# A change to a kernel

A Trainium2 kernel in raw Bass. Each change is traced through the code before it is run; then its result is given, and at the end why.

## The inputs

From the reference program:

~~~python
D_MODEL = 1024
BATCH = 1
SEQ = 1024
DEPTH = 1
D_CONV = D_MODEL
CONV_A_WIDTH = 31
D_RNN = 1536
N_RNN_HEADS = 16
RNN_HEAD_DIM = D_RNN // N_RNN_HEADS
CONV_B_WIDTH = 4
LRU_C = 8.0
D_FF = 4 * D_MODEL
EPS = 1e-6
SPLITS = (D_CONV, D_CONV, D_RNN, D_RNN, D_MODEL, D_MODEL)
D_IN = sum(SPLITS)
CHUNK = 64
GROUP_W = 512
N_GROUPS = 3
D_MIX = N_GROUPS * GROUP_W
H_A = 4
DH_A = GROUP_W // H_A
CONV_K = 4
POOL_WINDOWS = (2, 4, 8, 16)
N_POOL = len(POOL_WINDOWS)
DC_B = GROUP_W // N_POOL
H_C = 4
DH_C = GROUP_W // H_C
N_MEM = 256
_SIZES = (2 * GROUP_W, GROUP_W, GROUP_W, GROUP_W, 2 * H_A, GROUP_W, GROUP_W, GROUP_W, GROUP_W)
N_IN = sum(_SIZES)
_OFFS = tuple(int(v) for v in np.cumsum(_SIZES)[:-1])
_drawn_inputs = setup_inputs
def setup_inputs(seed=0):
    out = dict(first_inputs(seed))
    for name, value in second_inputs(seed + 1).items():
        if name != "x":
            out[name + "_2"] = value
    return out
def setup_inputs(seed=0):
    import zlib
    import numpy as np
    out = dict(_drawn_inputs(seed))
    spreads = {}
    factors = {'g_mix': 4.681,
     'conv_a_b': 3.622,
     'ln_g': 16.255,
     'ln_b': 26.858,
     'b_rg_a': 8.0,
     'b_rg_x': 8.0,
     'g_mlp': 3.041,
     'conv_b_2': 40.015,
     'mem_norm_g_2': 8.0,
     'mlstm_norm_g_2': 4.378,
     'pool_scale_2': 4.824}
    for name, (base, spread) in spreads.items():
        noise = np.random.default_rng([zlib.crc32(name.encode()), seed]).standard_normal(out[name].shape)
        drawn = base * np.exp(spread * noise) if base else spread * noise
        out[name] = __import__('jax').numpy.asarray(drawn.astype(out[name].dtype))
    for name, factor in factors.items():
        out[name] = (out[name] * factor).astype(out[name].dtype)
    return out
~~~

## The kernel

This version passes the check below. Parts that the changes do not touch are left out, as marked.

~~~python
import concourse.bass as bass
from concourse import mybir
from contextlib import ExitStack
F32 = mybir.dt.float32
F32R = mybir.dt.float32r
ALU = mybir.AluOpType
ACT = mybir.ActivationFunctionType
P = 128
HALF = 512
KB = 1024
SEQ = 1024
D = 1024
# ... lines 13 to 20 left out
NH = GROUP // HD
# ... lines 22 to 24 left out
NT = SEQ // P
DT = D // P
# ... lines 27 to 36 left out
ROWS = sum(n for _, n in PARAMS)
# ... lines 38 to 43 left out
NP, PAIR = NT // 2, 2 * P
PAD_A, PAD_B, PAD_C, PAD_U = TAPS_A - 1, TAPS_B - 1, TAPS_C - 1, 16
SCALE = float(HD) ** -0.5
class Points:
# ... lines 48 to 54 left out
    def up(self, sem, *points, by=1):
        self.count[sem] += by
        for point in points:
            assert not self.rehearsing or point not in self.known, point
            self.known[point] = (sem, self.count[sem])
        return self.sems[sem], by
    def at(self, *point):
        if self.rehearsing and point not in self.known:
            return next(iter(self.sems.values())), 0
        sem, value = self.known[point]
        return self.sems[sem], value
# ... lines 66 to 70 left out
    def wait_ge(self, sem, value):
        if self.past.get(id(sem), 0) < value:
            self.engine.wait_ge(sem, value)
            self.past[id(sem)] = value
# ... lines 75 to 83 left out
        before, self.names[i] = self.names[i], name
        return i, before
def build_program(nc, A, out):
    ctx = ExitStack()
    with ctx:
# ... lines 89 to 105 left out
        cut = lambda half: slice(half * HALF, (half + 1) * HALF)
        par = sb("par", "const", 0, [P, ROWS])
        parh = sb("parh", "const", 2048, [P, ROWS])
        ident = sb("ident", "const", 4096, [P, P])
        ones = sb("ones", "const", 4608, [P, 8])
# ... lines 111 to 121 left out
        ones_sq = sb("ones_sq", "const", 7040, [P, P])
# ... lines 123 to 128 left out
        banks = [ctx.enter_context(nc.psum_tensor(f"bank{i}", [P, HALF], F32)) for i in range(8)]
        mean_banks, sum_banks, stat_bank = banks[4:6], banks[6:8], banks[7]
        raw = [sb(f"raw{i}", "raw", 4096 * i, [P, 1024]) for i in range(2)]
        whi = [sb(f"whi{i}", "split", 8192 * i, [P, 1024], F32R) for i in range(3)]
        wlo = [sb(f"wlo{i}", "split", 8192 * i + 4096, [P, 1024], F32R) for i in range(3)]
# ... lines 134 to 136 left out
        blocks, number = [], {}
# ... lines 138 to 148 left out
        FIRST = [("xb", 0, 0), ("gb", 0, 0), ("gb", 0, 1)]
# ... lines 150 to 221 left out
        def weight_tiles(k):
            _, kt, cols = blocks[k]
            n = kt * cols
            return (raw[k % 2][:, 0:n], whi[k % 3][:, 0:n], wlo[k % 3][:, 0:n])
        def weight_views(k):
            _, kt, cols = blocks[k]
# ... lines 228 to 230 left out
        x_t = A["x_t"].rearrange("(j p) t -> p j t", p=P)
        x_in = sb("x_in", "y", 0, [P, DT, SEQ])
# ... lines 233 to 306 left out
        zc = sb("zc", "g", 12 * KB, [P, SEQ])
# ... lines 308 to 315 left out
        both = lambda p: slice(p * PAIR, (p + 1) * PAIR)
# ... lines 317 to 328 left out
        last_raw = sb("last_raw", "h", 48 * KB, [P, NH, PAIR])
        last_hi, last_lo = (sb(f"last_{n}", "h", 52 * KB + 4096 * m, [P, NH, PAIR], F32R) for m, n in enumerate(("hi", "lo")))
# ... lines 331 to 334 left out
        part = small[:, 120:120 + 2 * NT].rearrange("p (t c) -> p t c", c=2)
        flat2 = lambda t: t[:].rearrange("p h t -> p (h t)")
        out_rows = out.rearrange("b (t p) d -> p (b t) d", p=P)
# ... lines 338 to 344 stand in the diff
                    + [f"uc{j}" for j in range(KEPT)])
        signals = ["pe_done", "act_done", "dve_done", "pool_done", "w_hi_done", "w_lo_done"]
        points = Points({n: ctx.enter_context(nc.semaphore(n)) for n in signals}
                        | {f"{n}_landed": ctx.enter_context(nc.semaphore(f"{n}_landed")) for n in landings})
        up, at, now = points.up, points.at, points.now
        place = {}
        def sync(sp):
            w = Once(sp)
            loaded = [0]
            def landed(name, *point):
                return up(f"{name}_landed", *point, by=16)
            def ahead(k):
                while loaded[0] <= min(k + 1, last_block):
                    i = loaded[0]
                    loaded[0] += 1
                    pieces, kt, cols = blocks[i]
                    view = raw[i % 2][:, 0:kt * cols].rearrange("p (k c) -> p k c", k=kt)
                    if i >= 2:
                        w.wait_ge(*at("w", i - 2))
# ... lines 364 to 371 stand in the diff
                    if g:
                        w.wait_ge(*at("gate", g - 1, 2, n, 1))
                    pieces = list(gate_pieces(g, n))
                    for m, (dst, src) in enumerate(pieces):
# ... lines 376 to 384 stand in the diff
            ahead(1)
            for j in range(2, DT, 2):
                load_x(1, j)
            sp.dma_start(mask[:], A["mask"]).then_inc(*landed("mask", ("mask",)))
            ahead(number["xb", 0, 2] + 3)
            def spill(j):
                ahead(number["va", j + 2] + 1)
                w.wait_ge(*at("uc", j))
                sp.dma_start(uc_dram[j], u_in[j % 2][:, 0:SEQ]).then_inc(*landed(f"spill{j % 2}", ("spilled", j)))
# ... lines 394 to 401 left out
            for j in range(KEPT):
                w.wait_ge(*at("spilled", j))
                sp.dma_start(uc[j][:], uc_dram[j]).then_inc(*landed(f"uc{j}", ("reloaded", j)))
            ahead(number["ya", DT - 1] + 3)
            for j in range(DT):
                ahead(number["wo", j] + 2)
                for half in range(2):
# ... lines 409 to 413 left out
                    sp.dma_start(xcols[half][:], x_t[:, j, cut(half)]).then_inc(
                        *landed(f"xc{half}", ("xcols", j, half)))
            ahead(number["w1", FC - 1, DT - 1] + 2)
            w.wait_ge(*at("w1", FC - 1, DT - 1, 1))
            sp.dma_start(mem_in[:], A["mem_2"][0].rearrange("(t p) d -> p t d", p=P)).then_inc(*landed("mem", ("mem_in",)))
            w.wait_ge(*at("cleared"))
            for c0, col in ((0, Y_G), (32, Y_G + NH), (64, Y_G), (96, Y_G + NH)):
                sp.dma_start(gates_raw[:, :, c0:c0 + NH], gate_cols(col)).then_inc(
                    *landed("gates", *([("gates_in",)] if c0 == 96 else [])))
            sp.dma_start(rcnt[:], A["rcnt"]).then_inc(*landed("rcnt", ("rcnt",)))
            ahead(number["w2", FC - 1, DT - 1] + 2)
# ... lines 425 to 431 stand in the diff
            sp.dma_start(rows_dram[1], R(4)).then_inc(*landed("row_out"))
            sp.dma_start(mp_dram, mp4).then_inc(*landed("row_out", ("rows_out",)))
            w.wait_ge(*at("rows_out"))
            sp.dma_start(mprev[:].rearrange("p (h c) -> p h c", h=NH), mp_dram.partition_broadcast(P)).then_inc(
                *landed("mp", ("mprev",)))
            def load_maxima(c):
                tok = slice(c * P, (c + 1) * P)
                if c >= 2:
                    w.wait_ge(*at("den", c - 2))
                sp.dma_start(M_[c % 2][:], rows_dram[0, :, tok].partition_broadcast(P)).then_inc(*landed(f"mb{c % 2}", ("mb", c)))
            def load_floors(c):
                tok = slice(c * P, (c + 1) * P)
                if c >= 2:
                    w.wait_ge(*at("v2", c - 2))
                sp.dma_start(N_[c % 2][:], rows_dram[1, :, tok].partition_broadcast(P)).then_inc(*landed(f"nb{c % 2}", ("nb", c)))
            def store_gate(g):
                for half in range(2):
                    w.wait_ge(*at("za_gate", g, half))
                    sp.dma_start(sz_dram[g, :, cut(half)], work[0][:, cut(half)]).then_inc(*landed(f"sz_out{half}", ("sz_out", g, half)))
            def load_gate(p):
# ... lines 452 to 455 left out
                sp.dma_start(sz[:, 0:NH - 1, both(p)], sz_dram[0:NH - 1, :, both(p)].rearrange("h p t -> p h t")).then_inc(
                    *landed(f"sz_in{p}", ("sz", p)))
            def store(t):
                w.wait_ge(*at("x3", t))
                sp.dma_start(out_rows[:, t, :], x3[t % 4][:]).then_inc(*landed(f"out{t % 4}", ("stored", t)))
# ... lines 461 to 468 left out
            for c in range(NT):
# ... lines 470 to 474 left out
                if c == NH - 1:
                    w.wait_ge(*at("za", NH - 1, 1))
                    sp.dma_start(last_raw[:], w_out2[0:GROUP, 3 * PAIR:4 * PAIR].rearrange("(k p) c -> p k c", p=P)).then_inc(
                        *landed("last", ("last_raw",)))
                    sp.dma_start(grow[:], A["final_norm_g_2"].partition_broadcast(P)).then_inc(*landed("gain", ("gain",)))
# ... lines 480 to 490 left out
        def tensor(pe):
# ... lines 492 to 499 left out
            def three_products(target, left, right, start, point=None, stop=True):
# ... lines 501 to 504 left out
                if point:
                    last.then_inc(*up("pe_done", *point))
            def block_product(k, name, right, right_name, half, c=0, kt=DT, k0=0, stop=True, used=True):
                hi, lo = weight_views(k)
                b = bank(*name)
                w.wait_ge(*at("w", k))
                cs = slice(c * P, (c + 1) * P)
                for n in range(kt):
                    w.wait_ge(*at(f"{right_name}_lo", k0 + n, half))
                    point = [name] + ([("used", k)] if used else []) if n == kt - 1 else None
                    three_products(b[:], (hi[:, n, cs], lo[:, n, cs]),
# ... lines 516 to 524 left out
            def spread(column, half, name, b=None):
# ... lines 526 to 530 left out
                last.then_inc(*up("pe_done", (name, half)))
            def x_sums(half):
                b = bank("x_sums", half)
                w.wait_ge(*at("x_total", DT - 1, half))
                for q in range(4):
                    last = pe.matmul(b[:, q:q + 1], x_total[half][:, q * P:(q + 1) * P], ones[:, 0:1], start=True, stop=True)
                last.then_inc(*up("pe_done", ("x_sum", half)))
            def x_spread(half):
                w.wait_ge(*at("ident"))
                w.wait_ge(*at(f"x{half}"))
                spread(0, half, "x_scale")
# ... lines 542 to 554 stand in the diff
                rows_ = [a for a, cc in PAIRS if cc == c]
                for n in range(2):
                    w.wait_ge(*at("gate_w", g, n))
                    for half in range(2):
# ... lines 559 to 561 left out
                            last = pe.matmul(b[:], gate_w[n][:, PAIRS.index((a, c)), :], v[a][:, cut(half)], start=m == 0,
                                             stop=m == len(rows_) - 1)
                        last.then_inc(*up("pe_done", ("gate", g, c, n, half)))
# ... lines 565 to 576 stand in the diff
            for g in range(NG):
                for t in range(1 if g else 2, GT):
                    block(("gb", g, t), h, "h")
# ... lines 580 to 601 left out
            def mean_sum(half):
                w.wait_ge(*at("uc_total", DT - 1, half))
                w.wait_ge(*at("free", *sum_users[half]))
                pe.matmul(mean_banks[half][:], ones_sq[:], uc_total[:, cut(half)], start=True, stop=True).then_inc(
                    *up("pe_done", ("mean_sum", half)))
            def var_sum(half):
                w.wait_ge(*at("sq_total", DT - 1, half))
                w.wait_ge(*at("free", *sum_users[2 + half]))
                pe.matmul(sum_banks[half][:], ones_sq[:], sq_total[:, cut(half)], start=True, stop=True).then_inc(
                    *up("pe_done", ("var_sum", half)))
# ... lines 612 to 630 left out
            def x1_sum(half):
                w.wait_ge(*at("square_total", DT - 1, half))
                pe.matmul(sum_banks[half][:], ones_sq[:], squares[half][:], start=True, stop=True, skip_group_check=True).then_inc(
# ... lines 634 to 637 left out
            def stat_sums(half):
# ... lines 639 to 643 left out
                last.then_inc(*up("pe_done", ("stat", half)))
            def turn_memory(j):
# ... lines 646 to 650 left out
                turned.then_inc(*up("pe_done", ("mem_turned", j)))
            def key_block(c):
                k, b = number["kv", c], bank("kv", c)
                hi, lo = weight_views(k)
# ... lines 655 to 659 left out
            def value_block(c, value_banks):
                k = number["kv", c]
                hi, lo = weight_views(k)
# ... lines 663 to 690 left out
            def tiles_together(keys, half, right, right_name, middle=None):
                together = [bank(*key, half) for key in keys]
                for n in range(DT):
# ... lines 694 to 696 left out
                    for key, b in zip(keys, together):
                        if key == ("gates",):
# ... lines 699 to 702 left out
                            if n == DT - 1:
                                last.then_inc(*up("pe_done", (*key, half)))
                            continue
                        hi, lo = weight_views(number[key])
# ... lines 707 to 724 left out
            def pool_product(g):
                k = number["pw", g]
                hi, lo = weight_views(k)
# ... lines 728 to 742 left out
            last.then_inc(*up("pe_done", ("x_turned",)))
# ... lines 744 to 749 left out
            for g in range(NH):
                for tp in range(NT // 2):
# ... lines 752 to 757 left out
                    last.then_inc(*up("pe_done", ("scores", g, tp)))
                block(("zc", g), h3, "h3")
                for tp in range(NT // 2):
# ... lines 761 to 765 left out
                    last.then_inc(*up("pe_done", ("pt_turned", g, tp)))
                if g + 1 < NH:
                    block(("qc", g + 1), h3, "h3")
                for half in range(2):
# ... lines 770 to 774 left out
                    last.then_inc(*up("pe_done", ("read_out", g, half)))
# ... lines 776 to 779 left out
            def turn_values(g):
                w.wait_ge(*at("v_copy", g, 1))
                for half in range(2):
# ... lines 783 to 785 left out
                    last.then_inc(*up("pe_done", ("v_turned", g, half)))
# ... lines 787 to 793 left out
            def front(c):
# ... lines 795 to 799 left out
                last.then_inc(*up("pe_done", ("qk_scores", c)))
                if c < NT - 1:
# ... lines 802 to 804 left out
                    last.then_inc(*up("pe_done", ("k_turned", c)))
            def back(c):
# ... lines 807 to 818 left out
                last.then_inc(*up("pe_done", ("num", c)))
# ... lines 820 to 825 left out
                last.then_inc(*up("pe_done", ("den", c)))
# ... lines 827 to 836 left out
                last.then_inc(*up("pe_done", ("kv_chunk", c)))
            def head_var(c):
# ... lines 839 to 841 left out
                pe.matmul(b[:], mean_sq[:], flat2(D_[c % 2]), start=True, stop=True).then_inc(*up("pe_done", ("head_var", c)))
            def multiply_out(t):
                half, tok, own = t // 4, slice(t * P, (t + 1) * P), slice((t % 2) * P, (t % 2 + 1) * P)
                for m in range(2):
                    b = bank("oa", t, m)
                    w.wait_ge(*at("ya_lo", t))
                    for c in (2 * m, 2 * m + 1):
                        if c < 3:
                            k = number["oa", c]
                            w.wait_ge(*at("w", k))
                            hi, lo = weight_views(k)
                        else:
                            w.wait_ge(*at("last_lo"))
                            hi, lo = last_hi, last_lo
                        for g in range(NH):
                            three_products(b[:, (c % 2) * PAIR:(c % 2 + 1) * PAIR],
                                           (ya_hi[:, t // 2, g, own], ya_lo[:, g, tok]), (hi[:, g, :], lo[:, g, :]),
# ... lines 859 to 863 left out
                    last.then_inc(*up("pe_done", ("oa", t, m)))
# ... lines 865 to 883 left out
        def scalar(act):
            w = Once(act)
            split = [0]
            def ahead(k):
                while split[0] <= min(k, last_block):
                    i = split[0]
                    split[0] += 1
                    raw_, hi, _ = weight_tiles(i)
                    w.wait_ge(*at("raw", i))
# ... lines 893 to 898 stand in the diff
                return banks[place[name]]
            def split_hi(name, hi, source, scale=1.0):
                act.activation(hi, source, ACT.Copy, scale=scale).then_inc(*did(name))
            def root(columns, name):
# ... lines 903 to 915 stand in the diff
                for j in tiles:
                    w.wait_ge(*at("x_z", j, half))
                    w.wait_ge(*at(*FIRST[2], half))
# ... lines 919 to 934 stand in the diff
            for j in range(DT):
                x_square(j, 1)
            def xb_tile(g, t, halves=(0, 1)):
                j = g * GT + t
                for half in halves:
                    w.wait_ge(*(at("scaled", "xb", g, t, half) if ("xb", g, t) in FIRST else at("xb", g, t, half)))
# ... lines 941 to 945 left out
            def gb_tile(g, t, halves=(0, 1)):
                j = g * GT + t
                for half in halves:
                    w.wait_ge(*(at("scaled", "gb", g, t, half) if ("gb", g, t) in FIRST else at("gb", g, t, half)))
# ... lines 950 to 959 left out
                elif g:
# ... lines 961 to 1025 left out
            w.wait_ge(*at("par"))
# ... lines 1027 to 1219 left out
            def gate_rows(half):
# ... lines 1221 to 1226 left out
                for r0 in (0, 32):
                    act.activation(row[4][r0:r0 + NH, cut(half)], b[64 + r0:64 + r0 + NH, :], ACT.Copy).then_inc(
                        *did(*([("low_gates", half), ("free", "gates", half)] if r0 else [])))
            def u_tile(g, half):
                w.wait_ge(*at("u", g, half))
                w.wait_ge(*(at("pooled_lo", g - 1) if g else at("u_clear")))
                act.activation(uw[0][:, PAD_U + half * HALF:PAD_U + (half + 1) * HALF], bank("u", g, half)[:], ACT.Copy).then_inc(
# ... lines 1234 to 1261 left out
            for g in range(NH):
# ... lines 1263 to 1271 left out
                if g == 0:
                    w.wait_ge(*at("gates_sum", 1))
                    act.activation(R(2), row[1][32:32 + NH, :], ACT.Copy).then_inc(*did(("f_row",)))
# ... lines 1275 to 1282 left out
            def qc_tile(g):
                ahead(number["qc", g] + 2)
                for half in range(2):
                    w.wait_ge(*at("qc", g, half))
                    w.wait_ge(*(at("scores", g - 1, NT // 2 - 1) if g else at("yp_product", NH - 1, 1)))
                    act.activation(qc[:, cut(half)], bank("qc", g, half)[:], ACT.Copy).then_inc(
                        *did(("qc_copy", g, half), ("free", "qc", g, half)))
            qc_tile(0)
            for g in range(NH):
# ... lines 1292 to 1302 left out
                for half in range(2):
                    w.wait_ge(*at("zc", g, half))
                    w.wait_ge(*(at("zc_gate", g - 1, half) if g else at("yp_product", NH - 1, 1)))
                    act.activation(tmp2[half][:], bank("zc", g, half)[:], ACT.Tanh, scale=0.5).then_inc(*did(("zc_tanh", g, half)))
                for tp in range(NT // 2):
# ... lines 1308 to 1310 left out
                    act.activation(pt[:, :, tp * 2 * P:(tp + 1) * 2 * P], bank("pt", g, tp)[:].rearrange("p (m t) -> p m t", m=NM),
                                   ACT.Copy).then_inc(*did(("pt", g, tp), ("free", "pt", g, tp)))
# ... lines 1313 to 1323 left out
            for j in range(2 * NH):
                to = (q_all if j < NH else k_all)[:, j % NH, :]
                ahead(number["qk", j] + 2)
                for half in range(2):
                    w.wait_ge(*at("qk", j, half))
                    w.wait_ge(*(at("qk_conv", j - 1) if j else at("qk_pad")))
                    act.activation(work[0][:, PAD_C + half * HALF:PAD_C + (half + 1) * HALF], bank("qk", j, half)[:], ACT.Copy).then_inc(
# ... lines 1331 to 1334 left out
            for g in range(NH):
                ahead(number["v", g] + 2)
                for half in range(2):
# ... lines 1338 to 1342 left out
                    act.activation(work[g % 2][:, cut(half)], bank("v", g, half)[:], ACT.Copy).then_inc(
# ... lines 1344 to 1402 left out
            def split_heads(tiles):
                tok, p = slice(tiles[0] * P, (tiles[-1] + 1) * P), tiles[0] // 2
                own = slice(tiles[0] % 2 * P, (tiles[-1] % 2 + 1) * P)
                w.wait_ge(*at("heads", tiles[-1]))
                w.wait_ge(*at("za", NH - 1, 1))
                split_hi(("ya_hi", tiles[-1]), ya_hi[:, p, :, own], o_all[:, :, tok])
            def multiply_out(t):
                for m in range(2):
# ... lines 1411 to 1414 left out
                    act.activation(x3[t % 4][:, m * HALF:(m + 1) * HALF], b[:], ACT.Copy).then_inc(*did(("x3_copy", t, m)))
                    w.wait_ge(*now("act_done"))
                    act.activation(b[:], b[:], ACT.Square, accum_out=part[:, t, m:m + 1]).then_inc(
# ... lines 1418 to 1423 left out
            for c in range(NT):
# ... lines 1425 to 1427 left out
                    floors(NT - 1)
                back(c)
# ... lines 1430 to 1438 stand in the diff
                if c == 3:
                    ahead(last_block)
                if c in (6, 7):
# ... lines 1442 to 1447 stand in the diff
                    heads_root([c])
            split_heads([6])
            root(slice(0, 2), "out0")
            multiply_out(4)
            split_heads([7])
            root(slice(2, 4), "out2")
            multiply_out(5)
            root(slice(4, 6), "out4")
            multiply_out(6)
            root(slice(6, 7), "out6")
            multiply_out(7)
            root(slice(7, 8), "out7")
        def vector(dve):
            w = Once(dve)
            split = [0]
            def ahead(k):
                while split[0] <= min(k, last_block):
                    i = split[0]
                    split[0] += 1
                    raw_, hi, lo = weight_tiles(i)
                    w.wait_ge(*at("w_hi", i))
# ... lines 1469 to 1474 stand in the diff
                w.wait_ge(*now("dve_done"))
            def bank(*name):
                return banks[place[name]]
            def split_lo(name, lo, value, hi, *more):
                dve.tensor_tensor(lo, value, hi.bitcast(F32), ALU.subtract).then_inc(*did(name, *more))
            def scaled_lo(name, lo, value, scale, hi, *more):
                dve.scalar_tensor_tensor(lo, value, scale, hi.bitcast(F32), ALU.mult, ALU.subtract).then_inc(*did(name, *more))
# ... lines 1482 to 1487 left out
            dve.memset(ones[:], 1.0).then_inc(*did())
            dve.memset(ones_sq[:], 1.0).then_inc(*did(("ones",)))
# ... lines 1490 to 1493 left out
            def x_tiles(half, *tiles):
                for j in tiles:
                    w.wait_ge(*at("xg_hi", j, half))
                    scaled_lo(("xg_lo", j, half), h[1][j][:, cut(half)], x_in[:, j, cut(half)], C("g_mix", j), h[0][j][:, cut(half)])
            def x_totals(half, *tiles):
                total = x_total[half]
                for j in tiles:
                    w.wait_ge(*at("x_square", j, half))
                    own()
                    dve.tensor_tensor(total[:], x_sq[0][:] if j == 1 else total[:], x_sq[j][:], ALU.add).then_inc(
                        *did(("x_total", j, half)))
            def x_factors(half):
                columns = slice(half * 4, half * 4 + 4)
                w.wait_ge(*at("x_sum", half))
                dve.tensor_scalar(stat[:, columns], bank("x_sums", half)[:, 0:4], 1.0 / D, EPS, ALU.mult, ALU.add).then_inc(
                    *did((f"x{half}_mean",), ("free", "x_sums", half)))
# ... lines 1510 to 1518 left out
            def h_low(j, half):
                w.wait_ge(*at("h_hi", j, half))
                split_lo(("h_lo", j, half), h[1][j][:, cut(half)], x_z[j % 4][:], h[0][j][:, cut(half)])
            def h_tiles(half, *tiles):
                for j in tiles:
                    if half or j >= 4:
                        w.wait_ge(*(at("h_lo", j - 4, half) if j >= 4 else at("h_lo", j + 4, 0)))
                    dve.scalar_tensor_tensor(x_z[j % 4][:], x_in[:, j, cut(half)], C("g_mix", j), x_total[half][:], ALU.mult,
                                             ALU.mult).then_inc(*did(("x_z", j, half)))
                    if j:
# ... lines 1529 to 1546 stand in the diff
            for key in FIRST:
                scaled(key, 0)
            h_tiles(0, 0, 1)
# ... lines 1550 to 1556 left out
            for key in FIRST:
# ... lines 1558 to 1608 left out
            def taps(n):
                n *= 1.75
                while n > 0 and tap[0] < started[0]:
# ... lines 1612 to 1618 left out
                    elif s > LAST:
# ... lines 1620 to 1622 left out
                        elif s == LAST + 2:
                            dve.tensor_tensor(both_[:], both_[:], evens[:, 1:HALF + 1], ALU.subtract).then_inc(*did())
                        else:
                            dve.tensor_tensor(out_[:, 1::2], both_[:], odds[:], ALU.subtract).then_inc(*did(("uc", j)))
# ... lines 1627 to 1647 left out
            def yb_blocks(g):
                for c4 in range(4):
                    for c in range(2):
                        for half in range(2):
# ... lines 1652 to 1654 left out
                            points_ = [("yb_sum", g, j, half), ("free", "yb", g, c4, c, half)]
                            if g == 0:
                                dve.tensor_copy(to, b[:]).then_inc(*did(*points_))
                            else:
                                w.wait_ge(*at("yb_sum", g - 1, j, half))
                                dve.tensor_tensor(to, to, b[:], ALU.add).then_inc(*did(*points_))
# ... lines 1661 to 2006 left out
            def gate_sums():
# ... lines 2008 to 2010 left out
                dve.scalar_tensor_tensor(R(2), R(2), 0.0, R(3), ALU.min, ALU.subtract).then_inc(*did())
# ... lines 2012 to 2017 left out
                dve.tensor_tensor(R(0), R(0), R(3), ALU.subtract).then_inc(*did(("x_row",)))
            def gate_maxima():
                dve.memset(R(4), BIG).then_inc(*did())
                own()
                dve.memset(chunks(4)[:, :, 0:1], -BIG).then_inc(*did())
                own()
                dve.tensor_tensor_scan(R(2), R(4), R(0), -BIG, ALU.min, ALU.max).then_inc(*did())
                own()
                dve.tensor_tensor_scan(mm4, chunks(2)[:, :, P - 1], chunks(3)[:, :, P - 1], 0.0, ALU.max, ALU.add).then_inc(*did())
                dve.memset(mp4, 0.0).then_inc(*did())
                own()
                dve.tensor_copy(mp4[:, 1:NT], mm4[:, 0:NT - 1]).then_inc(*did())
                own()
                dve.tensor_tensor(chunks(1), chunks(2), mp4.unsqueeze(2).broadcast_to([NH, NT, P]), ALU.max).then_inc(*did(("m_row",)))
                own()
                dve.scalar_tensor_tensor(R(4), R(3), -1.0, R(1), ALU.mult, ALU.subtract).then_inc(*did(("nb_row",)))
            def silu2(to, scratch, b, points_):
                dve.scalar_tensor_tensor(to, scratch, 1.0, b, ALU.add, ALU.mult).then_inc(*did(*points_))
# ... lines 2036 to 2045 left out
            def pooled(g):
                window = WINDOWS[g]
                src, step, first = 0, 1, 1
                w.wait_ge(*at("u_copy", g, 1))
                own()
                while step < window:
# ... lines 2052 to 2055 left out
                    src, step = dst, step * 2
# ... lines 2057 to 2061 left out
                dve.scalar_tensor_tensor(uw[src][:, PAD_U:], uw[src][:, PAD_U:], 1.0 / window, uw[0][:, PAD_U:], ALU.mult,
                                         ALU.subtract).then_inc(*did(("pooled", g)))
# ... lines 2064 to 2071 left out
            def yp_tile(g):
                for half in range(2):
# ... lines 2074 to 2081 left out
                    split_lo(("yp_lo", g, half), yp[1][g][:, cut(half)], t[:], yp[0][g][:, cut(half)])
# ... lines 2083 to 2106 left out
            for half in range(2):
                b = bank("y1_scale", half)
                w.wait_ge(*at("y1_scale", half))
                for j in range(DT):
# ... lines 2111 to 2117 stand in the diff
                    scores = bank("scores", g, tp)[:].rearrange("p (q m) -> p q m", q=2)
                    top, total = small[:, 100 + 4 * tp:102 + 4 * tp], small[:, 102 + 4 * tp:104 + 4 * tp]
                    w.wait_ge(*at("scores", g, tp))
# ... lines 2121 to 2126 left out
                    dve.reciprocal(total, total).then_inc(*did())
                    own()
                    for q in range(2):
# ... lines 2130 to 2135 stand in the diff
                        w.wait_ge(*at("yc_product", g - 1, 1))
                    silu2(zc[:, cut(half)], tmp2[half][:], bank("zc", g, half)[:], [("zc_gate", g, half), ("free", "zc", g, half)])
                for half in range(2):
# ... lines 2139 to 2142 left out
                    dve.scalar_tensor_tensor(t[:], b[:], 0.5, zc[:, cut(half)], ALU.mult, ALU.mult).then_inc(
                        *did(("yc_product", g, half), ("free", "read_out", g, half)))
                    w.wait_ge(*at("yc_hi", g, half))
                    split_lo(("yc_lo", g, half), yc[1][g][:, cut(half)], t[:], yc[0][g][:, cut(half)])
# ... lines 2147 to 2174 left out
            def arguments(c):
# ... lines 2176 to 2178 left out
                if c < NT - 1:
                    dve.tensor_tensor(w_view[:, :, c], xc_view[:, :, c], ends_, ALU.subtract).then_inc(*did(("w_arg", c)))
                if 0 < c < NT - 1:
                    w.wait_ge(*at("mprev"))
                    dve.tensor_tensor(a_view[:, :, c], mp_view[:, :, c], ends_, ALU.subtract).then_inc(*did(("a_arg", c)))
# ... lines 2184 to 2186 left out
                dve.tensor_tensor(D_[n][:], mask[:].unsqueeze(1).broadcast_to([P, NH, P]), M_[n][:], ALU.subtract).then_inc(
# ... lines 2188 to 2238 left out
            def norm_rows(tiles):
                columns = slice(tiles[0], tiles[-1] + 1)
                w.wait_ge(*at("x3_square", tiles[-1], 1))
                dve.tensor_tensor(stat[:, columns], part[:, columns, 0], part[:, columns, 1], ALU.add).then_inc(*did())
# ... lines 2243 to 2258 left out
            def scale_heads(tiles):
                tok, p = slice(tiles[0] * P, (tiles[-1] + 1) * P), tiles[0] // 2
# ... lines 2261 to 2268 left out
            def last_head(tiles):
                tok = slice(tiles[0] * P, (tiles[-1] + 1) * P)
                view = o_all[:, NH - 1, tok]
                w.wait_ge(*at("za_gate", NH - 1, 1))
                own()
                dve.tensor_tensor(view, view, work[0][:, tok], ALU.mult).then_inc(*did(("heads", tiles[-1])))
            def low_heads(tiles):
                tok, p = slice(tiles[0] * P, (tiles[-1] + 1) * P), tiles[0] // 2
                own_ = slice(tiles[0] % 2 * P, (tiles[-1] % 2 + 1) * P)
                ov = o_all[:, :, tok]
                w.wait_ge(*at("ya_hi", tiles[-1]))
                split_lo(("ya_lo", tiles[0]), ya_lo[:, :, tok], ov, ya_hi[:, p, :, own_], *([("ya_lo", tiles[1])] if tiles[1:] else []))
# ... lines 2281 to 2287 left out
            for c in range(NT):
                back(c)
                if c == 3:
                    heads_inverse(1, 1)
# ... lines 2292 to 2300 stand in the diff
                    heads_inverse(3, 3)
                    gate_heads([2, 3])
                if c == 7:
# ... lines 2304 to 2312 left out
                    heads_inverse(c - 2, c - 1)
                if c == 6:
                    heads_inverse(4, 5)
# ... lines 2316 to 2321 stand in the diff
            heads_inverse(7, 7)
            gate_heads([7])
# ... lines 2324 to 2327 left out
        def gpsimd(pool):
            w = Once(pool)
            for n in range(2):
                pool.memset(gate_w[n][:], 0.0).then_inc(*up("pool_done", ("gate_w_clear", n)))
            w.wait_ge(*at("w1", FC - 1, DT - 1, 1))
            pool.memset(gates_raw[:], 0.0).then_inc(*up("pool_done", ("cleared",)))
# ... lines 2334 to 2342 left out
def kernel(**inputs):
# ... lines 2344 to 2349 left out
    rcnt = np.ones((P, 16 * NH), np.float32)
# ... lines 2351 to 2359 left out
    for name, a in [*inputs.items(), *constants.items()]:
        a = np.ascontiguousarray(a)
        arrays[f"in_{name}"] = a
        A[name] = nc.dram_tensor(f"in_{name}", a.shape, mybir.dt.from_np(a.dtype), kind="ExternalInput").ap()
# ... lines 2364 to 2367 left out
~~~

## The check

Each version is built for the chip and then run in the instruction-level simulator with its race detector on. The run must end, and the outputs must be finite and agree with the reference within bounds. A version can fail by a data race, a semaphore race, a deadlock, NaN or inf, wrong values, a read of memory that it has not written, or a refusal by the build. The simulator fills memory that was never written with NaN and refuses most reads of bytes that still belong to an earlier tile.

## Change 1, to the kernel above

~~~diff
--- before.py
+++ after.py
@@ -338,7 +338,7 @@
         SA_AT_SILU = [(0, 2), (0, 6), (1, 1)]
         by_half = [(j, half) for half in range(2) for j in range(DT)]
         add_keys = {"yb": GT, "ob": NH, "oc": NH}
-        landings = (["par", "gain_in"] + [f"x{half}_{j}" for half in range(2) for j in range(0, DT, 2)] + ["raw0", "raw1"]
+        landings = (["par", "gain_in"] + [f"x{half}_{j}" for half in range(2) for j in range(DT)] + ["raw0", "raw1", "first0", "first1"]
                     + ["ident", "mask", "gate0", "gate1", "xc0", "xc1", "mem", "gates", "bias", "rcnt", "row_out", "mp", "last", "gain"]
                     + [f"{n}{i}" for n in ("mb", "nb") for i in range(2)] + [f"sz_in{p}" for p in range(NP)]
                     + ["sz_out0", "sz_out1"] + [f"out{n}" for n in range(4)] + [ "spill0", "spill1"]
@@ -364,8 +364,14 @@
                     for n, ((c0, c1), src) in enumerate(pieces):
                         point = [("raw", i)] if n == len(pieces) - 1 else []
                         sp.dma_start(view[:, :, c0:c1], src).then_inc(*landed(f"raw{i % 2}", *point))
-            def load_x(half, j):
-                sp.dma_start(x_in[:, j:j + 2, cut(half)], x_t[:, j:j + 2, cut(half)]).then_inc(*landed(f"x{half}_{j}", ("x_in", j, half)))
+            def load_x(half, j, n=2):
+                points_ = [("x_in", j + m, half) for m in range(n)]
+                sp.dma_start(x_in[:, j:j + n, cut(half)], x_t[:, j:j + n, cut(half)]).then_inc(*landed(f"x{half}_{j}", *points_))
+            def load_part(i, part):
+                loaded[0] = 2
+                ks, ((_, src),) = slice(part * DT // 2, (part + 1) * DT // 2), blocks[i][0]
+                view = raw[i][:].rearrange("p (k c) -> p k c", k=DT)
+                sp.dma_start(view[:, ks, :], src[:, ks, :]).then_inc(*landed(*((f"raw{i}", ("raw", i)) if part else (f"first{i}", ("raw", i, 0)))))
             def load_gates(g):
                 for n in range(2):
                     w.wait_ge(*at("gate_w_clear", n))
@@ -376,9 +382,11 @@
                         point = [("gate_w", g, n)] if m == len(pieces) - 1 else []
                         sp.dma_start(dst, src).then_inc(*landed(f"gate{n}", *point))
             sp.dma_start(par[:, 0:DT], A["par"][:, 0:DT]).then_inc(*landed("gain_in", ("g_mix",)))
-            for j in range(0, DT, 2):
+            for j in range(4):
+                load_x(0, j, 1)
+                load_part(j % 2, j // 2)
+            for j in range(4, DT, 2):
                 load_x(0, j)
-                ahead(0)
             sp.dma_start(ident[:], A["ident"]).then_inc(*landed("ident", ("ident",)))
             sp.dma_start(par[:, DT:], A["par"][:, DT:]).then_inc(*landed("par", ("par_in",)))
             load_x(1, 0)
@@ -425,7 +433,7 @@
             sp.dma_start(bias[0:NH, 0:1], A["b_gates_2"][:, 0:NH].rearrange("l n -> n l")).then_inc(*landed("bias"))
             sp.dma_start(bias[32:32 + NH, 0:1], A["b_gates_2"][:, NH:2 * NH].rearrange("l n -> n l")).then_inc(
                 *landed("bias", ("bias",)))
-            ahead(number["zc", 0])
+            ahead(number["zc", 0] + 2)
             w.wait_ge(*at("m_row"))
             sp.dma_start(rows_dram[0], R(1)).then_inc(*landed("row_out"))
             w.wait_ge(*at("nb_row"))
@@ -542,13 +550,13 @@
             def x_blocks(keys, half, between=None, right_name="xg"):
                 together = [bank(*key, half) for key in keys]
                 for n in range(DT):
-                    if n == 2 and between:
+                    if n == 5 and between:
                         between(half)
                     w.wait_ge(*at(f"{right_name}_lo", n, half))
                     for key, b in zip(keys, together):
                         k = number[key]
                         hi, lo = weight_views(k)
-                        w.wait_ge(*at("w", k))
+                        w.wait_ge(*(at("w", k, 0) if k < 2 and n < DT // 2 else at("w", k)))
                         point = [(*key, half)] + ([("used", k)] if half else []) if n == DT - 1 else None
                         three_products(b[:], (hi[:, n, :], lo[:, n, :]), (h[0][n][:, cut(half)], h[1][n][:, cut(half)]), n == 0, point)
             def gate_tile(g, c):
@@ -565,12 +573,15 @@
             def conv_blocks(j):
                 block(("va", j), h, "h")
                 block(("ga", j), h, "h")
+            w.wait_ge(*at("ones"))
+            for _ in range(16):
+                pe.matmul(banks[7][:, 0:P], ones_sq[:], ones_sq[:], start=True, stop=True)
             x_blocks(FIRST[:2], 0)
             x_blocks(FIRST[2:], 0, x_sums)
+            x_blocks(FIRST[:1], 1)
             x_spread(0)
-            x_blocks(FIRST[:1], 1)
-            x_blocks(FIRST[1:2], 1, x_sums)
-            x_blocks(FIRST[2:], 1)
+            x_blocks(FIRST[1:2], 1)
+            x_blocks(FIRST[2:], 1, x_sums)
             x_spread(1)
             for half in range(2):
                 x_blocks([("xb", 0, t) for t in range(1, GT)], half, right_name="h")
@@ -893,6 +904,12 @@
                     if i >= 3:
                         w.wait_ge(*at("used", i - 3))
                     act.activation(hi, raw_, ACT.Copy).then_inc(*up("w_hi_done", ("w_hi", i)))
+            def first_part(i, part):
+                split[0] = 2
+                raw_, hi, _ = weight_tiles(i)
+                w.wait_ge(*(at("raw", i) if part else at("raw", i, 0)))
+                act.activation(hi[:, cut(part)], raw_[:, cut(part)], ACT.Copy).then_inc(
+                    *up("w_hi_done", ("w_hi", i) if part else ("w_hi", i, 0)))
             def did(*point):
                 return up("act_done", *point)
             def bank(*name):
@@ -903,13 +920,13 @@
                 w.wait_ge(*at(f"{name}_mean"))
                 act.activation(stat[:, columns], stat[:, columns], ACT.Sqrt).then_inc(*did((f"{name}_root",)))
             def x_square(j, half):
-                w.wait_ge(*at("x_in", j // 2 * 2, half))
+                w.wait_ge(*at("x_in", j, half))
                 if half:
                     w.wait_ge(*at("x_total", max(j, 1), 0))
                 act.activation(x_sq[j][:], x_in[:, j, cut(half)], ACT.Square).then_inc(*did(("x_square", j, half)))
             def x_tiles(half, *tiles):
                 for j in tiles:
-                    w.wait_ge(*at("x_in", j // 2 * 2, half))
+                    w.wait_ge(*at("x_in", j, half))
                     w.wait_ge(*at("g_mix"))
                     split_hi(("xg_hi", j, half), h[0][j][:, cut(half)], x_in[:, j, cut(half)], C("g_mix", j))
             def h_tiles(half, *tiles):
@@ -919,16 +936,15 @@
                     split_hi(("h_hi", j, half), h[0][j][:, cut(half)], x_z[j % 4][:])
             w.wait_ge(*at("ones"))
             act.activation(small[:, 0:8], ones[:], ACT.Sqrt).then_inc(*did(("table",)))
-            x_tiles(0, 0, 1)
-            ahead(0)
-            x_tiles(0, 2, 3)
-            ahead(1)
+            for j in range(4):
+                x_tiles(0, j)
+                first_part(j % 2, j // 2)
             x_tiles(0, 4, 5)
-            for j in range(4):
+            for j in range(3):
                 x_square(j, 0)
             x_tiles(0, 6, 7)
             ahead(2)
-            for j in range(4, DT):
+            for j in range(3, DT):
                 x_square(j, 0)
             x_tiles(1, *range(DT))
             root(slice(0, 4), "x0")
@@ -1430,9 +1446,6 @@
                 if c < NH:
                     za_tile(c)
                 else:
-                    if c == NH:
-                        w.wait_ge(*at("last_raw"))
-                        split_hi(("last_hi",), last_hi[:], last_raw[:])
                     multiply_out(c - NH)
                 if c in (3, 5):
                     split_heads([c - 3, c - 2])
@@ -1442,6 +1455,9 @@
                     split_heads([c - 2])
                 if c + 2 < NT:
                     front(c + 2)
+                if c == 3:
+                    w.wait_ge(*at("last_raw"))
+                    split_hi(("last_hi",), last_hi[:], last_raw[:])
                 if c in (1, 3, 5):
                     heads_root([c - 1, c])
                 if c in (6, 7):
@@ -1469,6 +1485,12 @@
                     if i >= 3:
                         w.wait_ge(*at("used", i - 3))
                     dve.tensor_tensor(lo, raw_, hi.bitcast(F32), ALU.subtract).then_inc(*up("w_lo_done", ("w", i)))
+            def first_part(i, part):
+                split[0] = 2
+                raw_, hi, lo = (t[:, cut(part)] for t in weight_tiles(i))
+                w.wait_ge(*(at("w_hi", i) if part else at("w_hi", i, 0)))
+                dve.tensor_tensor(lo, raw_, hi.bitcast(F32), ALU.subtract).then_inc(
+                    *up("w_lo_done", ("w", i) if part else ("w", i, 0)))
             def did(*point):
                 return up("dve_done", *point)
             def own():
@@ -1529,18 +1551,17 @@
                         h_low(j - 1, half)
                 if DT - 1 in tiles:
                     h_low(DT - 1, half)
-            x_tiles(0, 0, 1)
-            ahead(0)
-            x_tiles(0, 2, 3)
-            ahead(1)
+            for j in range(4):
+                x_tiles(0, j)
+                first_part(j % 2, j // 2)
             x_tiles(0, 4, 5)
-            x_totals(0, 1, 2, 3)
+            x_totals(0, 1, 2)
             x_tiles(0, 6, 7)
             ahead(2)
+            x_totals(0, *range(3, DT))
+            x_tiles(1, *range(DT))
             w.wait_ge(*at("par_in"))
             dve.tensor_scalar(parh[:], par[:], 0.5, None, ALU.mult).then_inc(*did(("par",)))
-            x_totals(0, 4, 5, 6, 7)
-            x_tiles(1, *range(DT))
             x_factors(0)
             x_totals(1, *range(1, DT))
             x_scale(0)
@@ -2111,7 +2132,6 @@
                     dve.scalar_tensor_tensor(y1[j][:, cut(half)], x1[j][:, cut(half)], C("g_final", j), b[:], ALU.mult,
                                              ALU.mult).then_inc(*did(("y1_start", j, half), *([("free", "y1_scale", half)] if j == DT - 1 else [])))
             add_blocks("ob", "y1_start")
-            gate_maxima()
             for g in range(NH):
                 ahead(number["qc", g] + 2)
                 for tp in range(NT // 2):
@@ -2130,6 +2150,8 @@
                         dve.tensor_scalar(pr[tp][:, q, :], pr[tp][:, q, :], total[:, q:q + 1], None, ALU.mult).then_inc(
                             *did(*([("pr", g, tp)] if q else [])))
                 ahead(number["zc", g] + 2)
+                if g == 0:
+                    gate_maxima()
                 for half in range(2):
                     w.wait_ge(*at("zc_tanh", g, half))
                     if g:
@@ -2292,9 +2314,6 @@
                     scale_heads([0, 1])
                 if c < NH:
                     za_tile(c)
-                elif c == NH:
-                    w.wait_ge(*at("last_hi"))
-                    split_lo(("last_lo",), last_lo[:], last_raw[:], last_hi[:])
                 if c == 3:
                     last_head([0, 1])
                 if c == 5:
@@ -2316,6 +2335,9 @@
                     gate_heads([4])
                 if c + 2 < NT:
                     weights(c + 2)
+                if c == 3:
+                    w.wait_ge(*at("last_hi"))
+                    split_lo(("last_lo",), last_lo[:], last_raw[:], last_hi[:])
             heads_inverse(6, 6)
             gate_heads([6])
             norm_rows([0, 1])
~~~

### Trace

1. Hunks in order.
 - `landings`: ten more DMA semaphores (`x{half}_{j}` for every j, `first0`, `first1`).
 - `load_x` gains a width `n`. `load_part` loads half of block 0 or 1 into `raw[i]`. The SP opening interleaves both.
 - SP `ahead(number["zc", 0])` gains `+ 2`.
 - PE: `between` moves from n == 2 to n == 5, waits on `("w", k, 0)` appear, 16 extra matmuls go into `banks[7]`, and the first blocks, sums and spreads are reordered.
 - ACT: `first_part`, per-tile `x_in` waits, a new opening order. `last_hi` moves from c == 4 to the end of c == 3.
 - DVE: `first_part`, a new opening order, `parh` later. `gate_maxima()` moves into g == 0. `last_lo` moves to the end of c == 3.

2. Semaphore count. Signals give 6. The landings give 2 + 16 + 4 + 14 + 4 + 4 + 2 + 4 + 2, plus KEPT, which is at most 8 by `DT`. That is near 66, against the 256 per core that the Trainium skill's overview gives. No shortage.

3. Does every `x_in` point exist? `load_x(0, j, 1)` for j = 0..3 registers `("x_in", j, 0)` on `x0_0`..`x0_3`. `load_x(0, 4)` registers 4 and 5 on `x0_4`, and `load_x(0, 6)` registers 6 and 7. Half 1 uses pairs from j = 0, 2, 4, 6. ACT's `at("x_in", j, half)` therefore finds the semaphore of the DMA that carries tile j, and each of those semaphores is used once, so 16 means the whole transfer landed.

4. `load_part` by hand. j = 0: (0, 0); j = 1: (1, 0); j = 2: (0, 1); j = 3: (1, 1). Part 0 fills k = 0..3, columns 0..511; part 1 fills 512..1023. `cut(part)` in both `first_part` helpers gives the same columns, and PE's `n < DT // 2` selects the same four tiles. Part 0 signals `first{i}`, part 1 signals `raw{i}`, so no in-flight pair shares a semaphore. The unpacking `((_, src),)` needs one piece per block; the block list is left out.

5. Counts on `w_hi_done` and `w_lo_done`: 1 = (0, 0), 2 = (1, 0), 3 = block 0, 4 = block 1, then 5 = block 2 from `ahead(2)`, since `split[0] = 2`. Each is raised by one engine with a strict FIFO queue, so value 3 covers part 0 also. SP's `ahead(1)` starts at `loaded[0] = 2` and waits for `("w", 0)` before overwriting `raw[0]`; by then DVE has read both halves, and ACT before it. PE waits `("w", k)` from n = 4 on. Reuse of the slot is covered.

6. ACT and DVE opening: is there a circular wait? ACT squares 0, 1, 2, then makes x tiles 6 and 7; DVE's `x_totals(0, 1, 2)` needs squares 0, 1 and 2 only. DVE's `ahead(2)` needs raw 2, which SP loads after `("w", 0)`, already raised. `x_totals(0, 3..7)` needs squares 3..7, which ACT issues after its own `ahead(2)`. Both engines then do `x_tiles(1, ...)`, and DVE's `x_factors(0)` waits for `x_sum` 0, which PE issues at n == 5 of the third block; that needs `xg_lo` 0..4, weights 2 and `x_total` 7, all earlier. No circle on these lines.

7. `parh` moved behind `x_tiles(1, ...)`. Its `par_in` load is issued by SP before `load_x(1, 0)`. The shown ACT wait `at("par")` comes after the squares of half 1, and those need `x0` first; DVE passes `parh` before `x_factors(0)`. The g_mix column is read from `par` itself. Nothing shown reads `parh` earlier.

8. The extra matmuls. They wait on `ones`, raised by the `ones_sq` memset, which follows `ones`. The operands are F32 [128, 128] in SBUF and the output 128 columns of one bank, start and stop both set, so legal. Could another engine hit bank 7 meanwhile? Later PE writes land behind these, as matmuls complete in program order per the PSUM page, and a reader of bank 7 waits on such a later product. The first real group begins with start set, so the leftover value 128 is not added in.

9. PE reorder. `h_hi` overwrites `h[0]` behind `at(*FIRST[2], half)`. In the new order `FIRST[2]` is still the last raw-x block of each half: half 0 runs 0, 1, 2 and half 1 runs 0, 1, 2. So no h tile is replaced while still to be read. `x_spread(0)` now comes after `x_blocks(FIRST[:1], 1)`, which needs `xg_lo(n, 1)`; DVE issues those before `x_factors(0)`.

10. Bank rotation is the harder question. If banks go round in issue order, the sequence is now 0, 1, 2, sums 3, block 4, scale 5, blocks 6 and 7, then `x_sums` 1 on a bank whose earlier owner must be freed; formerly that sum had a fresh one. If that owner is `("xb", 0, 0, 0)`, freeing it needs `scaled(key, 0)`. DVE's `scaled` follows `x_scale(0)`, fed by `x_spread(0)`, issued earlier on PE. A circle would arise only if ACT took the root of half 1 before emptying that tile. The allocator and that ACT order are left out, so this stays a residual risk and not a finding.

11. `x_total[1]` lifetime: `x_sums(1)` now reads it within the last block of half 1. It is replaced by the scale for half 1, which depends on the `x1` root, hence on `("x_sum", 1)`. Ordered.

12. `gate_maxima` now runs on DVE after `ahead(number["zc", 0] + 2)`. That call splits block zc0 + 2 and so needs it loaded. SP, before blocking on `m_row`, must have issued it: `ahead(zc0 + 2)` loads up to zc0 + 3. Loading zc0 + 3 waits `("w", zc0 + 1)`, which DVE raises before `gate_maxima`. With the old argument SP would have stopped at zc0 + 1 and DVE would have hung; the `+ 2` closes that.

13. Other consumers of the maxima: SP's `rows_dram` stores and the `mprev` load stand after `m_row` and `nb_row`. The PE turn of x before the g loop has its own point, `("x_row",)`, raised in `gate_sums`. Its wait is left out. The row tiles' storage against `pr` is also left out; the shown softmax scratch is `small[:, 100:...]`.

14. `last_hi` at the end of c == 3. ACT waits `last_raw`; SP issues it in its c == 3 pass after `at("za", NH - 1, 1)`. ACT has already run `za_tile(3)` in that pass, so the product is out. The bytes at 52 to 60 KB of "h" follow `last_raw`, thus that product. DVE waits `last_hi` after `weights(5)`, so ACT's `front(5)` is not starved; ACT's `split_heads([0, 1])` needs `last_head([0, 1])`, which DVE issues earlier in c == 3. PE's `at("last_lo")` first comes in `multiply_out`, still served. The removed c == 4 waits went with their blocks.

15. Weighing. No printed line yields a fault. The riskiest new ordering is DVE's split of zc0 + 2 ahead of `m_row`, closed by `ahead(number["zc", 0] + 2)`. The half-loaded weights are closed by `("w", k, 0)` and `("w", k)`. What remains is the unseen bank rotation in step 10, where the failure would be a hang. The forecast is that the version passes.

Verdict before the run: it passes the check (chance of passing: 77 in 100).

### Result

The version passed the check. It also gave the right result on a Trainium2 chip.

## Why change 1 passed

A near version failed with a semaphore race:

~~~text
SemaphoreRace: Activation (I-12322) waits for semaphore $124 raw0_landed >= 16, which can be met by SP (I-345) (incremented it to 16) and also by SP (I-349) (incremented it to 32): on hardware the wait may pass after either.
~~~

From that version to this one:

~~~diff
--- before.py
+++ after.py
@@ -339,5 +339,5 @@
         by_half = [(j, half) for half in range(2) for j in range(DT)]
         add_keys = {"yb": GT, "ob": NH, "oc": NH}
-        landings = (["par", "gain_in"] + [f"x{half}_{j}" for half in range(2) for j in range(DT)] + ["raw0", "raw1"]
+        landings = (["par", "gain_in"] + [f"x{half}_{j}" for half in range(2) for j in range(DT)] + ["raw0", "raw1", "first0", "first1"]
                     + ["ident", "mask", "gate0", "gate1", "xc0", "xc1", "mem", "gates", "bias", "rcnt", "row_out", "mp", "last", "gain"]
                     + [f"{n}{i}" for n in ("mb", "nb") for i in range(2)] + [f"sz_in{p}" for p in range(NP)]
@@ -372,5 +372,5 @@
                 ks, ((_, src),) = slice(part * DT // 2, (part + 1) * DT // 2), blocks[i][0]
                 view = raw[i][:].rearrange("p (k c) -> p k c", k=DT)
-                sp.dma_start(view[:, ks, :], src[:, ks, :]).then_inc(*landed(f"raw{i}", ("raw", i) if part else ("raw", i, 0)))
+                sp.dma_start(view[:, ks, :], src[:, ks, :]).then_inc(*landed(*((f"raw{i}", ("raw", i)) if part else (f"first{i}", ("raw", i, 0)))))
             def load_gates(g):
                 for n in range(2):
~~~

The easiest place to break is the split load of blocks 0 and 1. Each block now arrives as two DMAs with nothing between them that makes the second wait for the first. `load_part` signals the first half on `first{i}` and the second on `raw{i}`, so ACT's `w.wait_ge(*(at("raw", i) if part else at("raw", i, 0)))` names a semaphore that only one in-flight DMA can bring to its value.

The near version signalled both halves on `raw{i}`. Its message names ACT waiting for `raw0_landed >= 16`, which SP I-345 (to 16) or I-349 (to 32) can meet; these are likely parts 0 and 1 of block 0. The deciding rule is on the DMA skill page: a DMA's 16 increments come from engines that finish independently, so two DMAs in flight on one semaphore can reach 16 together before the first has landed. The message applies the same rule. ACT could then have rounded columns that had not arrived.

Later loads on `raw{i % 2}` are protected by `w.wait_ge(*at("w", i - 2))`: block 2 is issued after `("w", 0)`, which DVE raises after both halves were consumed. This version passed in the simulator and gave the right result on a chip.

The trace in hindsight. The forecast was right. Step 4 decided it: "Part 0 signals `first{i}`, part 1 signals `raw{i}`, so no in-flight pair shares a semaphore"; step 5 adds the wait that guards reuse.

Step 1 is right to say "ten more DMA semaphores". Half 0 and half 1 went from 4 names each to 8, which is eight more, and `first0`, `first1` are two more: ten in all, so the number stands, and its list in brackets agrees. Step 2's landing terms sum to 52; with the 6 signals that is 58, and with at most 8 for KEPT at most 66, so "near 66" holds as an upper count, below the 256 on the core, of which some are reserved.

Steps 4, 10 and 13 rested on left-out lines: the block list, bank rotation, the row tiles' storage. The result settles the feared hang in step 10 and the unpacking for this build.

To carry over. When one load is split into several DMAs that may be in flight together and a consumer waits for an early part, check that each such part has its own semaphore, and that any later DMA on that semaphore is issued only after the wait for the earlier load has passed or after that load has landed.
